# A change to a kernel

A Trainium2 kernel in raw Bass. Each change is traced through the code before it is run; then its result is given, and at the end why.

## The inputs

From the reference program:

~~~python
D_MODEL = 1024
BATCH = 1
SEQ = 128
DEPTH = 2
DEC_BATCH = 1
DEC_SEQ = 256
PAST_LEN = 128
GRID_W = 64
D_CONV = 512
CONV_K = 31
N_HEADS = 8
QK_NOPE = 64
QK_ROPE = 32
QK_DIM = QK_NOPE + QK_ROPE
V_DIM = 64
Q_LORA = 256
KV_LORA = 128
N_GROUPS = 4
EXPERTS_PER_GROUP = 4
N_EXPERTS = N_GROUPS * EXPERTS_PER_GROUP
TOP_K_IN_GROUP = 2
D_EXPERT = 256
ROPE_BASE = 10000.0
Q_BLOCK = 128
EPS = 1e-6
IN_W = 2 * D_CONV + Q_LORA + KV_LORA + QK_ROPE + 2 * D_MODEL
kernel_name = 'hybrid_conv_mla_hmoe_diffusion_step'
~~~

The reference program's inputs, by name, type and shape:

~~~text
x_prompt: float32 [1, 128, 1024]
x_sample: float32 [1, 256, 1024]
cache_ckv: float32 [1, 2, 128, 128]
cache_krope: float32 [1, 2, 128, 32]
c: float32 [1, 1024]
c_ctx: float32 [1024]
w_ada: float32 [2, 1024, 6144]
b_ada: float32 [2, 6144]
norm1: float32 [2, 1024]
w_in: float32 [2, 1024, 3488]
q_lora_norm: float32 [2, 256]
w_uq: float32 [2, 256, 768]
kv_lora_norm: float32 [2, 128]
w_ukv: float32 [2, 128, 1024]
q_norm: float32 [2, 96]
k_norm: float32 [2, 96]
w_o: float32 [2, 512, 1024]
conv_dw: float32 [2, 31, 512]
conv_dw_b: float32 [2, 512]
conv_ln_g: float32 [2, 512]
conv_ln_b: float32 [2, 512]
w_pw2: float32 [2, 512, 1024]
w_out: float32 [2, 1024, 1024]
norm2: float32 [2, 1024]
w_group: float32 [2, 1024, 4]
b_group: float32 [2, 4]
w_expert: float32 [2, 1024, 16]
b_expert: float32 [2, 16]
w1: float32 [2, 16, 1024, 256]
w3: float32 [2, 16, 1024, 256]
w2: float32 [2, 16, 256, 1024]
~~~

## The kernel

This version passes the check below. Parts that the changes do not touch are left out, as marked.

~~~python
from contextlib import ExitStack
import numpy as np
import concourse.bass as bass
from concourse import mybir
F32 = mybir.dt.float32
I32 = mybir.dt.int32
F32R = mybir.dt.float32r
ALU = mybir.AluOpType
ACT = mybir.ActivationFunctionType
AX_X = mybir.AxisListType.X
P = 128
LAYERS = 2
D = 1024
KD = D // P
CTX, LAT, PAST = 128, 256, 128
TOK = CTX + LAT
TT = TOK // P
# ... lines 18 to 24 left out
H, NOPE, ROPE, VD = 8, 64, 32, 64
QK = NOPE + ROPE
NF = ROPE // 4
QL, KVL = 256, 128
LAT_W = QL + KVL + ROPE
SMALL = 296
GROUPS, EPG = 4, 4
EXPERTS = GROUPS * EPG
FE = 256
# ... lines 34 to 39 left out
UNIT = 2048
SLOTS = 6
ADA_UNITS = 6 * D * KD // UNIT
ADA_FIRST = 2 * D * KD // UNIT
ADA_COLS = UNIT // KD
FIRST_STEPS = ADA_FIRST // 2
# ... lines 46 to 82 left out
PRE = [[e for e in pre_stream(l) if l < LAYERS - 1 or e[0] != "next"] for l in range(LAYERS)]
PRE_AT = [{e: n for n, e in enumerate(units)} for units in PRE]
PRE_UNITS = [len(units) for units in PRE]
PRE_BASE = [sum(PRE_UNITS[:l]) for l in range(LAYERS + 1)]
# ... lines 87 to 90 left out
SPLIT = [e for e in PRE[0] if e[0] in ("lat", "glu", "gate", "wo", "pw2", "wout")]
SPLIT_AT = {e: n for n, e in enumerate(SPLIT)}
PRE_SPLITS = len(SPLIT)
EARLY_SPLITS = SPLIT_AT[("wo", 0)]
MOE_PLACES = 4
def place_of(n):
    if SPLIT_AT[("gate", 0)] <= n < EARLY_SPLITS:
        return (n - SPLIT_AT[("gate", 0)]) % 2
    return (n - EARLY_SPLITS + 2) % 3 if n >= EARLY_SPLITS else n % 3
# ... lines 100 to 106 left out
_FIELDS = [("b_ada", 48), ("norm1", KD), ("norm2", KD), ("dw", KC * TAPS), ("dw_b", KC), ("ln_g", KC),
           ("ln_b", KC), ("q_lora", QL // P), ("kv_lora", 1), ("q_gain", 1), ("k_gain", 1),
           ("q_rope", ROPE), ("k_rope", ROPE),
           ("route_b", GROUPS + EXPERTS), ("route_w", KD * (GROUPS + EXPERTS)),
           ("cache_ckv", PAST), ("cache_kr", ROPE)]
FIELD = {}
NPAR = 0
for _n, _w in _FIELDS:
# ... lines 115 to 122 stand in the diff
CONV_GATES = [12, 8, 11, 8, 10, 5, 15, 15]
BACK_BANKS = (2, 3, 6, 7, 0, 1, 4, 5)
BACK_EARLY = 3
# ... lines 126 to 151 left out
SHIFT_ROWS = 32
# ... lines 153 to 185 left out
    def add(name, index, taker, bank=None):
# ... lines 187 to 190 left out
    add.next, add.banks = 0, ADA_BANK
# ... lines 192 to 224 left out
    add.next, add.banks = 0, ADA_BANK
# ... lines 226 to 254 left out
def build(nc, wpre, wmoe, x0, cond, par_in, const_in, x_out, ckv_out, kr_out):
    ctx = ExitStack()
    with ctx:
        def sem(name):
            return ctx.enter_context(nc.semaphore(name))
# ... lines 260 to 278 left out
        const = place("const", NCONST)
# ... lines 280 to 285 left out
        mod = v3(place("mod", 48 * 2), 48)
        amp = place("amp", 2 * KD * 2).rearrange("p (w c s) -> p w c s", w=2, c=KD)
        rs_at = region(Z_W)
        rs = place("rs", Z_W, at=rs_at)
        rms_flat = place("rms_rows", TT * P, F32R, at=rs_at)
# ... lines 291 to 300 left out
        rounds, before = counts[0:1, 0:LAYERS], counts[0:1, LAYERS:2 * LAYERS + 1]
        h_hi_at = region(KD * TOK)
        h_hi = v3(place("h_hi", KD * TOK, F32R, at=h_hi_at), KD)
        probsT = v3(place("probsT", TURNED * TOK, at=h_hi_at + 4 * (KD - TURNED) * TOK), TURNED)
        h_lo = v3(place("h_lo", KD * TOK, F32R), KD)
# ... lines 306 to 330 left out
        w_hi = [place(f"w_hi{n}", UNIT, F32R, at=places_at + 4 * 2 * UNIT * n) for n in range(2)]
        w_lo = [place(f"w_lo{n}", UNIT, F32R, at=places_at + 4 * (2 * n + 1) * UNIT) for n in range(2)]
# ... lines 333 to 338 left out
        shift_flat = place("shift_parts", KD * SHIFT_ROWS, F32R, at=work_at + 4 * TT * D)
# ... lines 340 to 356 left out
        hs = v3(place("hs", 2 * FE, at=gates_at + 4 * (KD * TOK + UNIT)), 2)
# ... lines 358 to 388 left out
        oh_r = v3(place("oh_r", (TT + 1) * 4, F32R), TT + 1)
# ... lines 390 to 420 left out
        ones = const[:, C_ONE:C_ONE + P]
        tri = const[:, C_TRI:C_TRI + P]
        slot_no = const[:, C_SLOT:C_SLOT + P]
        fold = const[:, C_FOLD:C_FOLD + QUAD]
        rope = const[:, C_ROPE:C_ROPE + 64].rearrange("p (t s a f) -> p t s a f", t=2, s=2, a=2)
        order4 = const[:, C_ORD:C_ORD + 4]
        def pf(name):
            a, b = FIELD[name]
            return par[:, a:b]
        route_w = pf("route_w").rearrange("p (c n) -> p c n", c=KD)
        dw = pf("dw").rearrange("p (c n) -> p c n", c=KC)
# ... lines 432 to 438 stand in the diff
        raw_used = sem("raw_used")
        set_up = sem("set_up")
# ... lines 441 to 447 left out
        split_hi = sem("split_hi")
# ... lines 449 to 459 left out
        h_hi_done = sem("h_hi_done")
# ... lines 461 to 468 left out
        layer_set = sem("layer_set")
# ... lines 470 to 473 left out
        lat_begun = sem("lat_begun")
# ... lines 475 to 477 left out
        h_ready = sem("h_ready")
# ... lines 479 to 517 left out
        def pre_slot(l, n):
            return (PRE_BASE[l] + n) % SLOTS
# ... lines 520 to 525 left out
        def turns_in(l, n):
            return 16 * ((PRE_BASE[l] + n) // SLOTS + 1)
# ... lines 528 to 552 left out
        def wait_made(eng, base, n):
            eng.wait_ge(split_lo, base + (n + 2))
        def make_hi(eng, l, base, use16, n):
            at = PRE_AT[l][SPLIT[n]]
            eng.wait_ge(w_landed[pre_slot(l, at)], use16 + turns_in(l, at))
            earlier = [m for m in range(EARLY_SPLITS if n >= EARLY_SPLITS else 0, n) if place_of(m) == place_of(n)]
            if earlier:
                eng.wait_ge(split_used, base + (earlier[-1] + 1))
            nc.scalar.activation(w_hi[place_of(n)], slot(pre_slot(l, at)), ACT.Copy).then_inc(split_hi, 1)
        def make_lo(eng, l, base, n):
            eng.wait_ge(split_hi, base + (n + 1))
            nc.vector.tensor_tensor(w_lo[place_of(n)], slot(pre_slot(l, PRE_AT[l][SPLIT[n]])),
                                    w_hi[place_of(n)].bitcast(F32), ALU.subtract).then_inc(split_lo, 1)
        def lower(out, whole, leading):
            return nc.vector.tensor_tensor(out, whole, leading.bitcast(F32), ALU.subtract)
        block = ctx.enter_context(nc.Block())
# ... lines 569 to 576 stand in the diff
                base = splits_before(sp, l, done)
                raw_base = PRE_BASE[l] - l * PRE_SPLITS
                def wait_read(n):
                    e = PRE[l][n]
                    if e in SPLIT_AT:
                        sp.wait_ge(split_lo, base + (SPLIT_AT[e] + 2))
                    else:
                        sp.wait_ge(raw_used, raw_base + sum(e not in SPLIT_AT for e in PRE[l][:n + 1]))
                for n in range(PRE_UNITS[l]):
                    if n >= SLOTS:
# ... lines 587 to 593 stand in the diff
                        at = moe_slot(l, m)
                        if layers_first and m < SLOTS:
                            wait_read(PRE_UNITS[l] - SLOTS + m)
                        else:
                            sp.wait_ge(split_lo, split_base + (PRE_SPLITS + m - SLOTS + 2))
                        sp.dma_start(slot(at), wmoe[l, pair, m]).then_inc(w_landed[at], 16)
# ... lines 600 to 602 left out
                sp.wait_ge(routed, l + 1)
                n = passes(sp, l)
                with sp.If(n > 1):
                    with sp.Fori(1, n) as p:
                        with sp.Fori(0, PAIRS) as pair:
                            experts(done + p * PAIRS + pair, pair)
                with sp.Else():
                    pass
            total = rounds_before(sp, LAYERS)
            for c in range(0, KD, 2):
                sp.wait_ge(x_moe, total * KD + (c + 2))
                sp.dma_start(x_out[:, c:c + 2, :], x[:, c:c + 2, :]).then_inc(x_stored, 16)
            sp.wait_ge(x_stored, 16 * KD // 2)
# ... lines 616 to 622 stand in the diff
                nc.gpsimd.memset(u[:, :, :], 0.0).then_inc(u_cleared, 1)
                wait_taken(pool, l, "latT", 2)
                pool.dma_start(ckv_out[l], ckvT[:, 0:CTX]).then_inc(ckv_stored, 16)
# ... lines 626 to 631 left out
                if l < LAYERS - 1:
                    pool.wait_ge(routed, l + 1)
                    pool.wait_ge(adaT_taken, batches_before(l, "late") + 1)
                    pool.dma_start(par, par_in[l + 1]).then_inc(par_loaded, 16)
        @block.tensor
        def _(pe):
            mm = nc.tensor.matmul
            held = []
            def first(ins):
                if held:
                    ins.then_inc(held.pop(0), 1)
                return ins
# ... lines 644 to 676 left out
            def ada_columns(batches):
                pe.wait_ge(ada_taken, batches)
                for c in range(2):
                    m = mm(ps[:, ADA_BANK, c * 32:(c + 1) * 32], ada_rows[:, c * P:(c + 1) * P], fold, start=True, stop=True)
                    if c == 0:
                        first(m)
                m.then_inc(adaT_full, 1)
            pe.wait_ge(loaded, 32)
            pe.wait_ge(condp_ready, 1)
            for l in range(LAYERS):
                done = rounds_before(pe, l)
                base = splits_before(pe, l, done)
                base16 = landed16(pe, done)
# ... lines 690 to 697 left out
                def raw_unit(kind, c):
                    at = PRE_AT[l][(kind, c)]
                    pe.wait_ge(w_landed[pre_slot(l, at)], base16 + turns_in(l, at))
                    return slot(pre_slot(l, at))
                def split_unit(kind, c, chunks, width=None):
                    n = SPLIT_AT[(kind, c)]
                    wait_made(pe, base, n)
                    used = chunks * width if width else UNIT
                    hi, lo = (v3(a[place_of(n)][:, 0:used], chunks) for a in (w_hi, w_lo))
# ... lines 707 to 745 left out
                def spread_root():
                    out = begin("spread")
                    pe.wait_ge(root_spread, l + 1)
                    for j in range(QUADS):
                        row = ident[:, QUAD * j:QUAD * j + 1].broadcast_to([P, P])
                        m = mm(out[:, j * QTOK:(j + 1) * QTOK], row, rs[:, 0:QTOK], start=(j == 0), stop=(j == QUADS - 1))
                    m.then_inc(psum_full, 1)
                def latent(c, outs):
                    if c < 2:
                        pe.wait_ge(lat_begun, l + 1)
                    else:
                        wait_made(pe, base, SPLIT_AT[("lat", c // 4)])
                    n = place_of(SPLIT_AT[("lat", c // 4)])
                    a = c % 4 * LAT_W
                    w = [(w_hi[n][:, a:a + LAT_W], w_lo[n][:, a:a + LAT_W])]
                    pe.wait_ge(h_ready, l * KD + (c + 1))
                    for t in range(TT):
                        m = split_product(outs[t][:, 0:LAT_W], pairs(h_hi, h_lo, KD, t * P, (t + 1) * P)[c:c + 1],
                                          w, start=(c == 0), stop=(c == KD - 1))
                        if c == KD - 1:
# ... lines 766 to 771 stand in the diff
                        wait_made(pe, base, n)
                    pe.wait_ge(h_ready, l * KD + (c + 1))
                    hi, lo = (v3(a[place_of(n)], KD)[:, c, :] for a in (w_hi, w_lo))
                    for half, out in enumerate(outs):
                        a, b = half * P, (half + 1) * P
                        m = split_product(out[:, 0:TOK], [(hi[:, a:b], lo[:, a:b])], pairs(h_hi, h_lo, KD, 0, TOK)[c:c + 1],
                                          start=(c == 0), stop=(c == KD - 1))
                        if c == KD - 1:
                            m.then_inc(psum_full, 1)
                    if c == KD - 1:
                        held.append(split_used)
# ... lines 783 to 803 stand in the diff
                            first_rows(b + 2, 0)
                            first_rows(b + 2, 1)
                else:
                    square_sum()
                    ada(PRE[l][0])
                    spread_root()
                    for e in PRE[l][1:ADA_AHEAD]:
                        ada(e)
                    outs = [begin("lat", t) for t in range(TT)]
# ... lines 813 to 822 left out
                for c in range(1, KC):
                    w = split_unit("glu", c, KD)
                    for half, name in enumerate(("glu_a", "glu_b")):
                        out = begin(name, c)
                        split_product(out[:, 0:TOK], w(half * P, (half + 1) * P), tokens).then_inc(psum_full, 1)
# ... lines 828 to 836 left out
                for j in range(2 * TT):
                    t, half = divmod(j, 2)
# ... lines 839 to 856 left out
                for c in range(KD):
                    w = split_unit("gate", c, KD)
                    for half in range(2):
                        out = begin("gate", 2 * c + half)
                        split_product(out[:, 0:TOK], w(half * P, (half + 1) * P), tokens).then_inc(psum_full, 1)
# ... lines 862 to 907 left out
                def wo_ahead(c):
                    n = SPLIT_AT[("wo", 0)]
                    hi, lo = (v3(a[place_of(n)], 4) for a in (w_hi, w_lo))
                    a, b = c * P, (c + 1) * P
                    if c == 0:
                        wait_made(pe, base, n)
# ... lines 914 to 919 left out
                hi, lo = (v3(a[place_of(n)], 4)[:, 3, :] for a in (w_hi, w_lo))
# ... lines 921 to 941 left out
                transposes(out, [shift_flat[:, b * P:(b + 1) * P].bitcast(F32) for b in range(2)]).then_inc(psum_full, 1)
# ... lines 943 to 984 left out
                for c in range(KD):
                    n, half = divmod(c, 2)
# ... lines 987 to 1079 left out
                def pair_round(i, leads, last):
# ... lines 1081 to 1083 left out
                    def up(e, half):
# ... lines 1085 to 1087 left out
                        if e == 0:
                            pe.wait_ge(hg_dve, i * QUARTERS + (2 * half + 2))
# ... lines 1090 to 1094 left out
                        hi, lo = v3(w_hi[m % MOE_PLACES], 4), v3(w_lo[m % MOE_PLACES], 4)
# ... lines 1096 to 1110 left out
                    def down(e):
# ... lines 1112 to 1116 left out
                        hi, lo = v3(w_hi[m % MOE_PLACES], 2), v3(w_lo[m % MOE_PLACES], 2)
# ... lines 1118 to 1189 left out
        def _(act):
            af = nc.scalar.activation
            count = [0]
            def chain(ins):
                count[0] += 1
                ins.then_inc(act_order, 1)
                act.wait_ge(act_order, count[0])
# ... lines 1197 to 1200 left out
            act.wait_ge(loaded, 32)
            af(cond_sb[:, :, :], cond_sb[:, :, :], ACT.Silu).then_inc(cond_ready, 1)
            act.wait_ge(set_up, 1)
            for l in range(LAYERS):
                done = rounds_before(act, l)
# ... lines 1206 to 1220 stand in the diff
                            act.wait_ge(x_moe, done * KD + (c + 1))
                            af(h[:, c, :], x[:, c, :], ACT.Square).then_inc(sq_ready, 1)
# ... lines 1223 to 1229 stand in the diff
                        act.wait_ge(xn_ready, l * KD + (c + 1))
                        for st, (a, b) in enumerate(((0, CTX), (CTX, TOK))):
# ... lines 1232 to 1237 stand in the diff
                norm()
                hi(3)
                for t in range(TT):
                    wait_full(act, l, "lat", t)
                    src = ps_of("lat", t)
# ... lines 1243 to 1248 stand in the diff
                for c in range(KC):
                    wait_full(act, l, "glu_b", c)
                    if c >= 2:
                        wait_taken(act, l, "glu_a", c - 2)
                    af(sig[:, c % 2, :], ps_of("glu_b", c)[:, 0:TOK], ACT.Sigmoid).then_inc(taken["act"], 1)
                    hi(4 + c)
                n_sq = 0
                for j in range(2 * TT):
                    t, half = divmod(j, 2)
# ... lines 1258 to 1267 left out
                for t in range(KT):
# ... lines 1269 to 1272 left out
                    af(k[:, t, :, 0:NOPE], src.rearrange("p (h d) -> p h d", h=H), ACT.Copy).then_inc(taken["act"], 1)
                    n_sq += 1
                    wait_full(act, l, "v", t)
                    af(v[:, t, :], ps_of("v", t), ACT.Copy).then_inc(taken["act"], 1)
# ... lines 1277 to 1300 left out
                def copy_pT(i):
# ... lines 1302 to 1305 left out
                    af(probsT[:, i % TURNED, 0:n], ps_of("pT", i)[:, 0:n], ACT.Copy).then_inc(taken["act"], 1)
                def oT_top(p):
                    wait_full(act, l, "oT", p)
                    af(oT_hi[:, p, :], ps_of("oT", p)[:, 0:TOK], ACT.Copy).then_inc(oT_hi_done, 1)
# ... lines 1310 to 1329 left out
                for c in range(KC):
                    af(cT_hi[:, c, 0:CTX], z[:, c, 0:CTX], ACT.Copy)
                    af(cT_hi[:, c, CTX:TOK], z[:, c, Z_LAT:Z_W], ACT.Copy).then_inc(cT_hi_done, 1)
# ... lines 1333 to 1336 left out
                af(srow, v3(ps_of("srow")[:, 0:2 * P], 2), ACT.Copy).then_inc(taken["act"], 1)
                for c in range(KD):
                    act.wait_ge(sum_raw, l * KD + (c + 1))
                    af(h_hi[:, c, :], gates[:, c, :], ACT.Copy).then_inc(sum_hi_done, 1)
# ... lines 1341 to 1344 left out
                def rows_top(c):
                    wait_full(act, l, "hrow", c)
                    af(hrow_hi[:, :, c * P:(c + 1) * P], v3(ps_of("hrow", c)[:, 0:TOK], TT), ACT.Copy).then_inc(hrow_hi_done, 1)
                for c in range(KD):
                    if 3 <= c < HROW_EARLY + 3:
                        rows_top(c - 3)
                    if c == KD - 1:
                        wait_full(act, l, "lrow")
                        af(lrow, ps_of("lrow")[:, 0:XW], ACT.Copy).then_inc(taken["act"], 1)
# ... lines 1354 to 1371 left out
                def sums_placed(i):
                    act.wait_ge(ind_full, i + 1)
                    af(places_sum, ps[:, 3, 0:PAIR * P], ACT.Copy).then_inc(ind_taken, 1)
                def make_hi_of(i):
                    mbase = act.snap(splits_before(act, l, i) + PRE_SPLITS)
                    m16 = act.snap(landed16(act, i))
                    def hi(m):
                        act.wait_ge(w_landed[moe_slot(l, m)], m16 + turns_in(l, PRE_UNITS[l] + m))
                        act.wait_ge(split_used, mbase + (m - MOE_PLACES + 1))
                        af(w_hi[m % MOE_PLACES], slot(moe_slot(l, m)), ACT.Copy).then_inc(split_hi, 1)
                    return hi
                def pair_round(i, last):
                    hi = make_hi_of(i)
                    nxt = act.snap(i + 1)
                    ex0 = act.snap(i * PAIR_EXPERTS)
                    def places(_):
                        for b in range(PAIR):
                            act.wait_ge(pickT_full, i * PAIR + (b + 1))
                            af(pickT[b], ps[:, 4 + b, 0:TOK], ACT.Copy).then_inc(pickT_taken, 1)
                    def silu(e):
# ... lines 1392 to 1396 left out
                        af(hs[:, e % 2, :], ps[:, 2 + e % 2, 0:FE], ACT.Silu, scale=cwg[:, e // EPG, EPG:EPG + 1]).then_inc(silu_done, 1)
                    def hT(e):
# ... lines 1399 to 1401 left out
                        af(hT_hi[:, e % 2, :, :], v3(ps[:, 6 + e % 2, 0:FE], 2), ACT.Copy).then_inc(hT_hi_done, 1)
                    def total(n):
                        b, half = divmod(n, 2)
# ... lines 1405 to 1408 left out
                        af(y_hi[b][:, half * 512:(half + 1) * 512], ps[:, half, :], ACT.Copy).then_inc(y_hi_done, 1)
# ... lines 1410 to 1416 left out
                with act.Fori(0, n) as p:
                    i0 = act.snap(done + p * PAIRS)
                    hi = make_hi_of(i0)
# ... lines 1420 to 1431 left out
        def _(dve):
            vt = nc.vector.tensor_tensor
            vs = nc.vector.tensor_scalar
            stt = nc.vector.scalar_tensor_tensor
            copy = nc.vector.tensor_copy
            count = [0]
            def mark(ins):
                count[0] += 1
                ins.then_inc(dve_order, 1)
                return count[0]
            def chain(ins):
                mark(ins)
                dve.wait_ge(dve_order, count[0])
# ... lines 1445 to 1448 left out
            mark(nc.vector.memset(eps[:, 0:1], EPS))
            mark(nc.vector.memset(eps[:, 1:2], EPS * QK))
            chain(nc.vector.memset(condp[:, :, :], 0.0))
            nc.vector.memset(before, 0).then_inc(set_up, 1)
# ... lines 1453 to 1459 stand in the diff
                copy(ada_rows, ps[:, ADA_BANK, 0:ADA_COLS]).then_inc(ada_taken, 1)
            def ada_finish(batches, out, bias, units):
                dve.wait_ge(adaT_full, batches)
                src = ps[:, ADA_BANK, 0:64].rearrange("p (c u s) -> p c u s", c=2, s=2)[:, :, 0:units, :]
                vt(out.rearrange("p (u c) s -> p c u s", c=2), src,
                   bias.rearrange("p (u c) -> p c u", c=2).unsqueeze(3).broadcast_to([P, 2, units, 2]), ALU.add
                   ).then_inc(adaT_taken, 1)
            def first_finish(b):
# ... lines 1468 to 1471 left out
                vt(out, src, bias.unsqueeze(3).broadcast_to([P, 2, 2, 2]), ALU.add).then_inc(adaT_taken, 1)
            dve.sem_inc(split_lo, 1)
            dve.sem_inc(x_moe, KD)
            for l in range(LAYERS):
                done = rounds_before(dve, l)
                base = splits_before(dve, l, done)
                def add_squares(c):
                    dve.wait_ge(sq_ready, l * 2 * KD + (KD + c + 1))
                    m = vt(rs[:, 0:TOK], h[:, 0, :] if c == 1 else rs[:, 0:TOK], h[:, c, :], ALU.add)
                    if c == KD - 2:
# ... lines 1482 to 1488 stand in the diff
                def first_gain(b):
# ... lines 1490 to 1509 stand in the diff
                else:
                    dve.wait_ge(adaT_taken, batches_before(l, "ada"))
                    gain(0, "norm1").then_inc(layer_set, 1)
                    root()
                    lat_part(0, 2 * LAT_W).then_inc(lat_begun, 1)
                def norm(below):
                    wait_full(dve, l, "spread")
                    for c in range(KD):
                        for st, (a, b) in enumerate(((0, CTX), (CTX, TOK))):
                            m = stt(h[:, c, a:b], x[:, c, a:b], amp[:, 0, c, st:st + 1], ps_of("spread")[:, a:b],
                                    ALU.mult, ALU.mult)
                        m.then_inc(xn_ready, 1)
                        if l > 0:
                            if c > 0:
                                below(c - 1)
                            if c == 1:
                                lat_part(2 * LAT_W, 4 * LAT_W).then_inc(split_lo, 1)
                            if c in (2, 4):
                                lo(c // 2)
                        elif c % 2:
                            if c == 1:
                                lat_part(0, 2 * LAT_W).then_inc(lat_begun, 1)
                            below(c - 1)
                            below(c)
                            if c == 1:
                                lat_part(2 * LAT_W, 4 * LAT_W).then_inc(split_lo, 1)
# ... lines 1536 to 1539 left out
                if l > 0:
                    dve.wait_ge(layer_set, FIRST_STEPS + l)
                def below(c):
                    dve.wait_ge(h_hi_done, l * KD + (c + 1))
                    for st, (a, b) in enumerate(((0, CTX), (CTX, TOK))):
                        m = stt(h_lo[:, c, a:b], h[:, c, a:b], mod[:, c, st:st + 1],
                                h_hi[:, c, a:b].bitcast(F32), ALU.add, ALU.subtract)
                        if c == KD - 1 and st == 0:
                            m.then_inc(taken["dve"], 1)
                    m.then_inc(h_ready, 1)
                norm(below)
# ... lines 1551 to 1556 stand in the diff
                    src = ps_of("lat", t)
                    vs(cq[:, t, :], src[:, 0:QL], lat_r[:, t:t + 1], None, ALU.mult)
                    vs(ckv[:, t, :], src[:, QL:QL + KVL], lat_r[:, 3 + t:4 + t], None, ALU.mult)
                    copy(kr[:, t, :], src[:, QL + KVL:QL + KVL + ROPE]).then_inc(taken["dve"], 1)
                mark(copy(kr[:, TT, :], pf("cache_kr")))
# ... lines 1562 to 1582 left out
                for c in range(KC):
# ... lines 1584 to 1589 left out
                    if c == LATT_AFTER:
                        mark(copy(ckvT[:, TOK:KEYS], pf("cache_ckv")))
                        for n in range(3):
                            wait_full(dve, l, "latT", n)
                            part = pf("q_lora")[:, n:n + 1] if n < 2 else pf("kv_lora")
                            dst = cqT[:, n, :] if n < 2 else ckvT[:, 0:TOK]
                            vs(dst, ps_of("latT", n)[:, 0:TOK], part, None, ALU.mult).then_inc(taken["dve"], 1)
# ... lines 1597 to 1602 left out
                def rotate(rows, tile):
                    part = rows[:, :, NOPE:QK].rearrange("p h (a s f) -> p h a s f", a=2, s=2)
# ... lines 1605 to 1629 left out
                vt(hs4, hs4, kr_ss.unsqueeze(2).broadcast_to([P, KT, H]), ALU.add).then_inc(head_summed, 1)
# ... lines 1631 to 1635 left out
                def gain_queries():
                    dve.wait_ge(dve_order, count[0])
                    part = q.rearrange("p t h d -> p (t h) d")[:, :, NOPE:QK]
                    mark(vt(part, part, bc_row(pf("q_rope"), TT * H), ALU.mult))
                def rotate_key_rows():
                    dve.wait_ge(qk_ready, l * 2 + 1)
                    chain(vt(krg, kr, bc_row(pf("k_rope"), KT), ALU.mult))
                    part = krg[:, 1:TT, :].rearrange("p t (a s f) -> p t a s f", a=2, s=2)
# ... lines 1644 to 1681 left out
                gain(1, "norm2").then_inc(gain2_ready, 1)
# ... lines 1683 to 1699 left out
                def lo_half(half):
                    n = EARLY_SPLITS
                    a, b = half * (UNIT // 2), (half + 1) * (UNIT // 2)
                    dve.wait_ge(split_hi, base + (n + 1))
# ... lines 1704 to 1733 left out
                shift2 = mod[:, 3 * KD:4 * KD, :]
                def lower_conv():
                    for c in range(KC):
                        dve.wait_ge(cT_hi_done, l * KC + (c + 1))
# ... lines 1738 to 1744 stand in the diff
                    lower(shift_parts[:, :, :, 2:6:3], by_quarter, shift_parts[:, :, :, 0:6:3]).then_inc(shift_split, 1)
                splits = iter(range(EARLY_SPLITS + 3, PRE_SPLITS))
                for c in range(KD):
# ... lines 1748 to 1754 left out
                def finish_sum(c):
                    dve.wait_ge(sum_hi_done, l * KD + (c + 1))
                    lower(h_lo[:, c, :], gates[:, c, :], h_hi[:, c, :]).then_inc(merged, 1)
# ... lines 1758 to 1774 left out
                for c in range(KD):
# ... lines 1776 to 1790 left out
                    for st, (a, b) in enumerate(((0, CTX), (CTX, TOK))):
                        m = vs(xa[:, c, a:b], x[:, c, a:b], amp[:, 1, c, st:st + 1], None, ALU.mult)
# ... lines 1793 to 1795 left out
                            lo(n)
                            break
                mark(copy(prev[0:1, :], before[0:1, l:l + 1]))
# ... lines 1799 to 1805 stand in the diff
                for t in range(1, TT):
                    mark(copy(top[:, t, :, 3:6:2], rms[:, t:t + 1].unsqueeze(2).broadcast_to([P, QUADS, 2])))
                dve.wait_ge(dve_order, count[0])
                mark(lower(top[:, 0, :, 1], rms[:, 0:1].broadcast_to([P, QUADS]), top[:, 0, :, 0]))
                mark(lower(top[:, 1:TT, :, 4], rms[:, 1:TT].unsqueeze(2).broadcast_to([P, TT - 1, QUADS]), top[:, 1:TT, :, 3]))
                def b4(a):
                    return a.unsqueeze(2).broadcast_to([P, TT, 4])
                def one_hot(dst, src, m):
                    chain(vt(tie, src, b4(m), ALU.is_ge))
                    chain(stt(tie, tie, -8.0, order4.unsqueeze(1).broadcast_to([P, TT, 4]), ALU.mult, ALU.add))
# ... lines 1816 to 1826 left out
                one_hot(oh_r[:, 0:TT, :], g_lg, best).then_inc(onehot_ready, 1)
# ... lines 1828 to 1890 left out
                def make_lo_of(i):
                    mbase = dve.snap(splits_before(dve, l, i) + PRE_SPLITS)
                    def lo(m):
                        dve.wait_ge(split_hi, mbase + (m + 1))
                        lower(w_lo[m % MOE_PLACES], slot(moe_slot(l, m)), w_hi[m % MOE_PLACES]).then_inc(split_lo, 1)
                    return lo
                def pair_round(i, pair, last):
# ... lines 1898 to 1919 left out
                    def total(n):
                        b, half = divmod(n, 2)
                        dve.wait_ge(y_hi_done, i * (2 * PAIR) + (n + 1))
                        lo512, hi512 = half * 512, (half + 1) * 512
                        lower(y_lo[b][:, lo512:hi512], ps[:, half, :], y_hi[b][:, lo512:hi512]).then_inc(y_dve, 1)
# ... lines 1925 to 1957 left out
def _pre_units(w, l):
# ... lines 1959 to 1961 left out
    latent = _fold(w_in[:, i0:i3], LAT_W).reshape(P, 2, 4 * LAT_W)
    ukv = w["w_ukv"][l].reshape(KVL, H, NOPE + VD)
    ukv = np.concatenate([ukv[:, :, :NOPE].reshape(KVL, -1), ukv[:, :, NOPE:].reshape(KVL, -1)], axis=1)
    by = {"lat": np.concatenate([_unit(latent[:, n]) for n in range(2)]), "glu": _fold(glu, 256),
          "gate": _fold(w_in[:, i3:], 256), "uq": _unit(_fold(w["w_uq"][l], H * QK)[0]), "ukv": _unit(ukv),
          "pw2": _fold(w["w_pw2"][l], 512), "wo": _fold(w["w_o"][l], 512), "wout": _fold(w["w_out"][l], 256),
          "ada": _fold(w["w_ada"][l], ADA_COLS), "first": _fold(w["w_ada"][l], ADA_COLS),
          "late": _fold(w["w_ada"][l], ADA_COLS), "next": _fold(w["w_ada"][(l + 1) % LAYERS], ADA_COLS)}
    return np.stack([by[kind][n] for kind, n in PRE[l]])
# ... lines 1971 to 1976 left out
def _columns(a):
    return a.reshape(-1, P).T
def _params(w, l):
# ... lines 1980 to 1982 left out
    parts = {
        "b_ada": np.concatenate([_columns(w["b_ada"][l])[:, 16:], _columns(w["b_ada"][(l + 1) % LAYERS])[:, :16]], axis=1),
        "norm1": _columns(w["norm1"][l]), "norm2": _columns(w["norm2"][l]),
        "dw": w["conv_dw"][l].reshape(TAPS, KC, P).transpose(2, 1, 0).reshape(P, -1),
        "dw_b": _columns(w["conv_dw_b"][l]), "ln_g": _columns(w["conv_ln_g"][l]), "ln_b": _columns(w["conv_ln_b"][l]),
        "q_lora": _columns(w["q_lora_norm"][l]), "kv_lora": _columns(w["kv_lora_norm"][l]),
        "q_gain": head_gain(w["q_norm"][l]), "k_gain": head_gain(w["k_norm"][l]),
        "q_rope": row(w["q_norm"][l][NOPE:]), "k_rope": row(w["k_norm"][l][NOPE:]),
        "route_b": row(np.concatenate([w["b_group"][l], w["b_expert"][l]])),
        "route_w": route.reshape(KD, P, NR).transpose(1, 0, 2).reshape(P, -1),
# ... lines 1993 to 2000 stand in the diff
    c[:, C_SLOT:C_SLOT + P] = np.arange(P)
    c[:, C_FOLD:C_FOLD + QUAD] = np.arange(P)[:, None] % QUAD == np.arange(QUAD)
    freqs = (np.float32(10000.0) ** (-np.arange(NF, dtype=np.float32) / np.float32(NF))).astype(np.float32)
    n = np.arange(LAT)
    ang = np.stack([(n // GRID_W).astype(np.float32)[:, None] * freqs, (n % GRID_W).astype(np.float32)[:, None] * freqs], 1)
    table = np.stack([np.cos(ang), np.sin(ang)], 1).reshape(2, P, 2 * 2 * NF)
    c[:, C_ROPE:C_ROPE + 64] = table.transpose(1, 0, 2).reshape(P, 64)
    c[:, C_ORD:C_ORD + 4] = np.arange(4)
    return c
def kernel(**inputs):
    import concourse.bacc as bacc
    from concourse.bass_utils import run_bass_kernel_spmd
    w = {n: np.asarray(a) for n, a in inputs.items()}
    tokens = np.concatenate([w["x_prompt"][0], w["x_sample"][0]], axis=0)
    arrays = {
        "wpre": np.concatenate([_pre_units(w, l) for l in range(LAYERS)]),
        "wmoe": np.stack([_moe_units(w, l) for l in range(LAYERS)]),
# ... lines 2018 to 2024 stand in the diff
    outs = [("x_out", (P, KD, TOK)), ("ckv_out", (LAYERS, P, CTX)), ("kr_out", (LAYERS, CTX, ROPE))]
    args += [nc.dram_tensor(n, s, F32, kind="ExternalOutput").ap() for n, s in outs]
# ... lines 2027 to 2030 left out
~~~

## The check

Each version is built for the chip and then run in the instruction-level simulator with its race detector on. The run must end, and the outputs must be finite and agree with the reference within bounds. A version can fail by a data race, a semaphore race, a deadlock, NaN or inf, wrong values, a read of memory that it has not written, or a refusal by the build. The simulator fills memory that was never written with NaN and refuses most reads of bytes that still belong to an earlier tile.

## Change 1, to the kernel above

~~~diff
--- before.py
+++ after.py
@@ -115,8 +115,9 @@
     FIELD[_n] = (NPAR, NPAR + _w)
     NPAR += _w
 NR = GROUPS + EXPERTS
-C_ID, C_ONE, C_TRI, C_SLOT, C_FOLD, C_ROPE, C_ORD, C_ADA = 0, 128, 256, 384, 512, 544, 544 + 64, 544 + 68
-NCONST = C_ADA + 16
+C_FOLD, C_ADA, C_NORM, C_ID, C_ONE, C_TRI, C_SLOT, C_ROPE, C_ORD = 0, 32, 48, 56, 184, 312, 440, 568, 632
+NCONST = C_ORD + 4
+C_EARLY = C_TRI
 QUAD = 32
 QUADS = P // QUAD
 CONV_GLU = [6, 10, 10, 4]
@@ -432,7 +433,10 @@
         def slot(s, n=1):
             return ring[:, s * UNIT:(s + n) * UNIT]
         loaded = sem("loaded")
-        x_loaded = sem("x_loaded")
+        x_loaded = [sem(f"x_loaded{n}") for n in range(2)]
+        const_loaded = sem("const_loaded")
+        lat_landed = sem("lat_landed")
+        lat_hi = sem("lat_hi")
         u_cleared = sem("u_cleared")
         par_loaded = sem("par_loaded")
         w_landed = [sem(f"w_landed{s}") for s in range(SLOTS)]
@@ -569,8 +573,9 @@
         @block.sync
         def _(sp):
             sp.dma_start(cond_sb[:, :, :], cond).then_inc(loaded, 16)
-            sp.dma_start(const[:, :], const_in).then_inc(loaded, 16)
-            sp.dma_start(x[:, :, :], x0).then_inc(x_loaded, 16)
+            sp.dma_start(const[:, 0:C_EARLY], const_in[:, 0:C_EARLY]).then_inc(loaded, 16)
+            for a in (0, KD // 2):
+                sp.dma_start(x[:, a:a + KD // 2, :], x0[:, a:a + KD // 2, :]).then_inc(x_loaded[a // (KD // 2)], 16)
             sp.wait_ge(set_up, 1)
             for l in range(LAYERS):
                 done = rounds_before(sp, l)
@@ -587,7 +592,12 @@
                         wait_read(n - SLOTS)
                     elif l > 0:
                         sp.wait_ge(split_lo, base + (n - SLOTS + 2))
-                    sp.dma_start(slot(pre_slot(l, n)), wpre[PRE_BASE[l] + n]).then_inc(w_landed[pre_slot(l, n)], 16)
+                    into, unit = slot(pre_slot(l, n)), wpre[PRE_BASE[l] + n]
+                    if l == 0 and PRE[l][n] == ("lat", 0):
+                        sp.dma_start(into[:, 0:2 * LAT_W], unit[:, 0:2 * LAT_W]).then_inc(lat_landed, 16)
+                        sp.dma_start(into[:, 2 * LAT_W:4 * LAT_W], unit[:, 2 * LAT_W:4 * LAT_W]).then_inc(w_landed[pre_slot(l, n)], 16)
+                        continue
+                    sp.dma_start(into, unit).then_inc(w_landed[pre_slot(l, n)], 16)
                 def experts(i, pair, layers_first=False):
                     split_base = splits_before(sp, l, i)
                     for m in range(PAIR_UNITS):
@@ -616,7 +626,9 @@
             sp.wait_ge(ckv_stored, 32 * LAYERS)
         @block.gpsimd
         def _(pool):
+            pool.wait_ge(lat_landed, 16)
             pool.dma_start(par, par_in[0]).then_inc(par_loaded, 16)
+            pool.dma_start(const[:, C_EARLY:NCONST], const_in[:, C_EARLY:NCONST]).then_inc(const_loaded, 16)
             for l in range(LAYERS):
                 pool.wait_ge(sq_ready, l * 2 * KD + KD)
                 settle(pool)
@@ -766,6 +778,24 @@
                             m.then_inc(psum_full, 1)
                     if c % 4 == 3:
                         held.append(split_used)
+                def first_latents(outs):
+                    n = place_of(SPLIT_AT[("lat", 0)])
+                    def parts(c, hs, ws, start):
+                        for t in range(TT):
+                            m = mm(outs[t][:, 0:LAT_W], hs[:, c, t * P:(t + 1) * P], ws[n][:, c * LAT_W:(c + 1) * LAT_W],
+                                   start=(start and c == 0), stop=False)
+                            if held:
+                                first(m)
+                    pe.wait_ge(lat_hi, 1)
+                    for c in range(2):
+                        pe.wait_ge(h_hi_done, c + 1)
+                        parts(c, h_hi, w_hi, True)
+                    pe.wait_ge(lat_begun, 1)
+                    for c in range(2):
+                        parts(c, h_hi, w_lo, False)
+                    for c in range(2):
+                        pe.wait_ge(h_ready, c + 1)
+                        parts(c, h_lo, w_hi, False)
                 def first_glu(c, outs):
                     n = SPLIT_AT[("glu", 0)]
                     if c == 0:
@@ -783,21 +813,22 @@
                 if l == 0:
                     square_sum()
                     first_rows(0, 0)
+                    spread_root()
                     first_rows(0, 1)
-                    spread_root()
                     ada_columns(1)
                     outs = [begin("lat", t) for t in range(TT)]
                     glus = [begin(name, 0) for name in ("glu_a", "glu_b")]
                     for b in range(FIRST_STEPS):
-                        latent(2 * b, outs)
                         if b == 0:
+                            first_latents(outs)
                             first_rows(1, 0)
                             first_rows(1, 1)
-                        elif b < FIRST_STEPS - 1:
-                            ada_columns(b + 2)
-                        latent(2 * b + 1, outs)
-                        if b == 0:
                             ada_columns(2)
+                        else:
+                            latent(2 * b, outs)
+                            if b < FIRST_STEPS - 1:
+                                ada_columns(b + 2)
+                            latent(2 * b + 1, outs)
                         first_glu(2 * b, glus)
                         first_glu(2 * b + 1, glus)
                         if b < FIRST_STEPS - 2:
@@ -1206,15 +1237,19 @@
                 base = splits_before(act, l, done)
                 base16 = landed16(act, done)
                 af(lat_r[:, 0:1], eps[:, 0:1], ACT.Sqrt)
-                act.wait_ge(x_loaded, 16)
                 def hi(n):
                     make_hi(act, l, base, base16, n)
+                def lat_half(half):
+                    a, b = half * 2 * LAT_W, (half + 1) * 2 * LAT_W
+                    return af(w_hi[place_of(0)][:, a:b], slot(pre_slot(0, PRE_AT[0][("lat", 0)]))[:, a:b], ACT.Copy)
                 def norm():
                     if l > 0:
                         act.wait_ge(split_used, base)
                         hi(0)
                     if l == 0:
                         for c in range(0, KD, 2):
+                            if c % (KD // 2) == 0:
+                                act.wait_ge(x_loaded[c // (KD // 2)], 16)
                             af(h[:, c, :], x[:, c, :], ACT.Square).then_inc(sq_ready, 1 if c < KD - 2 else KD // 2 + 1)
                     else:
                         for c in range(KD):
@@ -1223,7 +1258,11 @@
                     wait_full(act, l, "ss", 0)
                     af(rs[:, 0:QTOK], ps_of("ss", 0)[:, 0:QTOK], ACT.Sqrt, bias=eps[:, 0:1],
                        scale=1.0 / D).then_inc(taken["act"], 1)
-                    hi(1 if l > 0 else 0)
+                    if l > 0:
+                        hi(1)
+                    else:
+                        act.wait_ge(lat_landed, 16)
+                        lat_half(0).then_inc(lat_hi, 1)
                     for c in range(KD):
                         if l > 0 and c == 0 or l == 0 and c % 2 == 0:
                             act.wait_ge(layer_set, c // 2 + 1 if l == 0 else FIRST_STEPS + l)
@@ -1232,6 +1271,8 @@
                             m = af(h_hi[:, c, a:b], h[:, c, a:b], ACT.Identity, bias=mod[:, c, st:st + 1], scale=1.0)
                         m.then_inc(h_hi_done, 1)
                         if l == 0 and c == 1:
+                            act.wait_ge(w_landed[pre_slot(0, PRE_AT[0][("lat", 0)])], base16 + turns_in(0, PRE_AT[0][("lat", 0)]))
+                            lat_half(1).then_inc(split_hi, 1)
                             hi(1)
                         if c == 3:
                             hi(2)
@@ -1243,6 +1284,7 @@
                     for n, (a, b) in enumerate(((0, QL), (QL, QL + KVL), (QL + KVL, QL + KVL + ROPE))):
                         dst = lat_ss[:, n * 3 + t:n * 3 + t + 1] if n < 2 else kr_ss[:, t:t + 1]
                         af(unused[:, t * LAT_W + a:t * LAT_W + b], src[:, a:b], ACT.Square, accum_out=dst)
+                act.wait_ge(par_loaded, l * 16 + 16)
                 chain(af(unused[:, TT * LAT_W:TT * LAT_W + ROPE], pf("cache_kr"), ACT.Square, accum_out=kr_ss[:, TT:TT + 1]))
                 af(lat_r[:, 0:3], lat_ss[:, 0:3], ACT.Sqrt, bias=eps[:, 0:1], scale=1.0 / QL)
                 af(lat_r[:, 3:6], lat_ss[:, 3:6], ACT.Sqrt, bias=eps[:, 0:1], scale=1.0 / KVL).then_inc(lat_rms, 1)
@@ -1453,7 +1495,7 @@
             dve.wait_ge(loaded, 32)
             dve.wait_ge(cond_ready, 1)
             copy(condp[:, :, COND_AT:COND_AT + 2], cond_sb[:, :, :]).then_inc(condp_ready, 1)
-            mark(vs(oh_r[:, TT, :], const[:, 0:GROUPS], 0.0, None, ALU.mult))
+            mark(vs(oh_r[:, TT, :], const[:, C_ID:C_ID + GROUPS], 0.0, None, ALU.mult))
             rewind()
             def ada_copy(batches):
                 dve.wait_ge(ada_full, batches)
@@ -1482,7 +1524,8 @@
                         m.then_inc(sums_ready, 1)
                     else:
                         chain(m)
-                dve.wait_ge(par_loaded, l * 16 + 16)
+                if l > 0:
+                    dve.wait_ge(par_loaded, l * 16 + 16)
                 def gain(which, name, a=0, b=KD):
                     return stt(amp[:, which, a:b, :], mod[:, 24 * which + 8 + a:24 * which + 8 + b, :], 1.0,
                                pf(name)[:, a:b].unsqueeze(2).broadcast_to([P, b - a, 2]), ALU.add, ALU.mult)
@@ -1490,20 +1533,27 @@
                     ada_copy(b + 1)
                     first_finish(b)
                     dve.wait_ge(adaT_taken, b + 1)
-                    gain(0, "norm1", 2 * b, 2 * b + 2).then_inc(layer_set, 1)
+                    part = slice(2 * b, 2 * b + 2)
+                    stt(amp[:, 0, part, :], mod[:, 8 + 2 * b:10 + 2 * b, :], 1.0,
+                        const[:, C_NORM:C_NORM + KD][:, part].unsqueeze(2).broadcast_to([P, 2, 2]), ALU.add, ALU.mult
+                        ).then_inc(layer_set, 1)
                     dve.wait_ge(layer_set, b + 1)
                 def lo(n):
                     make_lo(dve, l, base, n)
                 def lat_part(a, b):
-                    dve.wait_ge(split_hi, base + 1)
+                    if l == 0 and a == 0:
+                        dve.wait_ge(lat_hi, 1)
+                    else:
+                        dve.wait_ge(split_hi, base + 1)
                     return lower(w_lo[place_of(0)][:, a:b], slot(pre_slot(l, PRE_AT[l][SPLIT[0]]))[:, a:b],
                                  w_hi[place_of(0)][:, a:b])
                 def root():
                     wait_taken(dve, l, "ss", 0)
                     nc.vector.reciprocal(rs[:, 0:QTOK], rs[:, 0:QTOK]).then_inc(root_spread, 1)
                 if l == 0:
-                    dve.wait_ge(x_loaded, 16)
                     for c in range(1, KD, 2):
+                        if c % (KD // 2) == 1:
+                            dve.wait_ge(x_loaded[c // (KD // 2)], 16)
                         vt(h[:, c, :], x[:, c, :], x[:, c, :], ALU.mult).then_inc(sq_odd, 1)
                     root()
                     first_gain(0)
@@ -1551,6 +1601,9 @@
                 if l > 0:
                     below(KD - 1)
                 lo(3)
+                if l == 0:
+                    dve.wait_ge(par_loaded, 16)
+                    dve.wait_ge(const_loaded, 16)
                 dve.wait_ge(lat_rms, l + 1)
                 chain(nc.vector.reciprocal(lat_r, lat_r))
                 for t in range(TT):
@@ -1738,7 +1791,7 @@
                         lower(cT_lo[:, c, 0:CTX], z[:, c, 0:CTX], cT_hi[:, c, 0:CTX])
                         m = lower(cT_lo[:, c, CTX:TOK], z[:, c, Z_LAT:Z_W], cT_hi[:, c, CTX:TOK])
                     m.then_inc(conv_act, 1)
-                    chain(vs(shift_flat, const[:, 0:KD * SHIFT_ROWS], 0.0, None, ALU.mult))
+                    chain(vs(shift_flat, const[:, C_ID:C_ID + KD * SHIFT_ROWS], 0.0, None, ALU.mult))
                     by_quarter = shift2.rearrange("p (j b) s -> p j b s", b=2)
                     chain(copy(shift_parts[:, :, :, 0:6:3], by_quarter))
                     mark(copy(shift_parts[:, :, :, 1:6:3], by_quarter))
@@ -1799,7 +1852,7 @@
                 wait_taken(dve, l, "ss", 1)
                 mark(nc.vector.reciprocal(inv, rms))
                 mark(nc.vector.reciprocal(cwr[:, :, EPG], rms))
-                mark(vs(rms_flat, const[:, 0:TT * P], 0.0, None, ALU.mult))
+                mark(vs(rms_flat, const[:, C_ID:C_ID + TT * P], 0.0, None, ALU.mult))
                 dve.wait_ge(dve_order, count[0])
                 top = rms_rows.rearrange("p t (j n) -> p t j n", j=QUADS)
                 mark(copy(top[:, 0, :, 0:3:2], rms[:, 0:1].unsqueeze(2).broadcast_to([P, QUADS, 2])))
@@ -1993,8 +2046,10 @@
         "cache_ckv": w["cache_ckv"][0, l].T, "cache_kr": w["cache_krope"][0, l],
     }
     return np.concatenate([parts[n] for n, _ in _FIELDS], axis=1)
-def _constants():
-    c = np.zeros((P, C_ADA), np.float32)
+def _constants(w):
+    c = np.zeros((P, NCONST), np.float32)
+    c[:, C_ADA:C_ADA + 2 * ADA_FIRST] = _columns(w["b_ada"][0])[:, 0:2 * ADA_FIRST]
+    c[:, C_NORM:C_NORM + KD] = _columns(w["norm1"][0])
     c[:, C_ID:C_ID + P] = np.eye(P)
     c[:, C_ONE:C_ONE + P] = 1.0
     c[:, C_TRI:C_TRI + P] = np.triu(np.ones((P, P)), 1)
@@ -2018,7 +2073,7 @@
         "x0": np.ascontiguousarray(tokens.reshape(TOK, KD, P).transpose(2, 1, 0)),
         "cond": np.ascontiguousarray(np.stack([_columns(w["c_ctx"]), _columns(w["c"][0])], axis=2)),
         "par_in": np.stack([_params(w, l) for l in range(LAYERS)]),
-        "const_in": np.concatenate([_constants(), _columns(w["b_ada"][0])[:, :16]], axis=1),
+        "const_in": _constants(w),
     }
     nc = bacc.Bacc("TRN2", target_bir_lowering=False, num_devices=1)
     args = [nc.dram_tensor(n, a.shape, F32, kind="ExternalInput").ap() for n, a in arrays.items()]
~~~

### Trace

1. Hunks in order.
- Constants: new order FOLD 0, ADA 32, NORM 48, ID 56, ONE 184, TRI 312, SLOT 440, ROPE 568, ORD 632; NCONST 636, C_EARLY 312.
- Semaphores: `x_loaded` becomes two; `const_loaded`, `lat_landed`, `lat_hi` are new.
- SP: loads only const 0:312 and x in two halves; layer 0 `("lat", 0)` is loaded in two pieces of 832 columns.
- Pool: waits `lat_landed`, then loads par, then const 312:636.
- PE: `first_latents`; `spread_root` moves between `first_rows(0, 0)` and `first_rows(0, 1)`; chunks 0 and 1 are done together.
- ACT: x waits per half, `lat_half(0)` and `lat_half(1)`, a par wait before `cache_kr`.
- DVE: the par wait moves later for layer 0, `first_gain` reads C_NORM, `lat_part` waits `lat_hi`, zeroing reads start at C_ID.
- Host: `_constants(w)` fills ADA and NORM.

2. Do the fields tile the tensor? 0+32, +16=48, +8=56, +128=184, +128=312, +128=440, +128=568, +64=632, +4=636. There is no overlap. ADA_FIRST = 2*1024*8/2048 = 8, so 16 bias columns go to 32:48, and norm1 gives 8 columns at 48:56. The host array has 636 columns, and both DMAs slice it identically. The line that binds `ident` is left out; nothing printed shows it at a literal 0.

3. Early const readers. `loaded` reaches 32 from cond and the early part, two DMAs, and PE and DVE wait for 32, the full sum. `fold`, `ones`, ID, ADA and NORM lie below 312. The `oh_r` zeroing reads 56:60. `shift_flat` reads 56:312 (8*32 = 256 columns), all early. `rms_flat` reads 56:440, which reaches into TRI, so it needs the late part loaded even though it multiplies by 0.0. DVE executes `dve.wait_ge(const_loaded, 16)` after `lo(3)` in layer 0, long before that line, so it reads loaded bytes. ROPE and ORD are read by DVE in `rotate` and `one_hot`, also later. A PE use of `tri` is not printed; the one-hots reach other engines through `onehot_ready`, which DVE raises after its wait.

4. x halves. ACT takes c=0,2,4,6 and waits x_loaded[0] at c=0 and x_loaded[1] at c=4. DVE takes c=1,3,5,7, where c%4==1 holds at 1 and 5, the two semaphores again. Later DVE reads of even chunks in `norm` follow both of its waits. `sq_ready` still ends at 1+1+1+5 = 8, which Pool awaits.

5. par in layer 0. Who reads it before the new waits? `first_gain` used norm1 and now reads const. The first bias keeps its ADA columns; the body of `first_finish` is left out. ACT's `cache_kr` read follows `act.wait_ge(par_loaded, l * 16 + 16)`. DVE's copy of `cache_kr` comes after its own wait. Can the second par DMA satisfy the wait for 16? Pool issues it after `routed` 1, which DVE gives after `lat_rms`, which ACT raises after its par wait. The 16 can come only from the first load. In layer 1 both waits are for 32, as counted.

6. Pool start. `pool.wait_ge(lat_landed, 16)` depends on SP reaching lat 0. The position of lat 0 in the stream is left out, but SP before it could wait only for raw readers or splits. `first_rows` does not visibly need par or late const. No printed path makes lat 0 wait for Pool.

7. Split lat unit. LAT_W = 416, so the pieces are 0:832 and 832:1664. Columns 1664:2048 of the slot stay unloaded. Does anything read them? `hi(0)`, the full-width copy, now runs only for l > 0; `lat_half` reads 0:832 and 832:1664; neither `lat_part` call goes past 4*LAT_W. PE's last column for c=3 is 3*416+416 = 1664. The unloaded columns are never touched. `w_landed` for the slot gets exactly 16 from the second piece, so `turns_in` still counts correctly.

8. Split counts. `split_hi` becomes 1 through `lat_half(1)`, then `hi(1)` makes it 2. `split_lo` is 1 from `sem_inc`, then 2 after `lat_part(2 * LAT_W, 4 * LAT_W)`. The first lower waits `lat_hi`, which ACT raises after `lat_landed`, so raw and high bytes are both ordered. Slot reuse waits `split_lo` 2; DVE has by then seen `lat_hi` and `split_hi`, covering both ACT reads.

9. `spread_root` moved. It waits `root_spread` 1. DVE calls `root()` before `first_gain(0)`, and root needs `ss` taken by ACT, which follows `square_sum`. None of these needs `first_rows(0, 1)`. The printed order of ss, spread, lat completions on `psum_full` is kept, provided `first_rows` leaves that semaphore alone (left out; it serves ADA_BANK). The pending held increment stays for `first_rows(0, 1)` or a later matmul: late at worst, still issued.

10. `first_latents` as a circle? PE waits `lat_hi` 1 (ACT before its chunk loop), then `h_hi_done` 1 and 2. ACT needs `layer_set` 1 and `xn_ready` 1, 2. DVE gives `layer_set` from `first_gain(0)`, fed by `ada_columns(1)`, already issued on PE. DVE raises `xn_ready` 2 before its c==1 block. That block does `lat_part(0,...)`, giving `lat_begun`, then `below(0)` and `below(1)`, giving `h_ready` 1 and 2. PE then issues rows for batch 1 and `ada_columns(2)`. Could DVE demand batch 1 before `below(1)`? The printed c==1 sequence has no such call; lines 1536 to 1539 come after it. The second `lat_part` needs `split_hi` 1, which ACT gives after c==1 without PE. The chain closes.

11. PSUM in `first_latents`. For c=0 each of three outs gets start once; c=1 and the other passes add. A 416-column fp32 output takes 1664 bytes, and `begin` gives each its own output. The Trainium skill's PSUM page says `first_mm` clears the whole bank's bits on the quadrants the matmul writes; the starts come first within each output, so no partial sum is lost. The terms are h_hi*w_hi, h_hi*w_lo, h_lo*w_hi for both chunks; `latent(2)` continues with start False. `h_lo` is read only after `h_ready`, and `w_lo` 0:832 after `lat_begun`. ACT writing w_hi 832:1664 meanwhile is disjoint.

12. Trips. b=0: latents 0,1, rows 1, columns 2, glu 0,1, rows 2. b=1: latent 2, columns 3, latent 3, glu 2,3, rows 3. b=2: latent 4, columns 4, latent 5, glu 4,5. b=3: latents 6,7, glu 6,7. Batches 1 to 4 are each done once. `held` pops one semaphore per matmul and collides with no other then_inc in `parts`.

13. Operands: the `first_gain` slice of const is [P,2] broadcast to [P,2,2], matching amp and mod. ACT copies go SBUF to SBUF, and Pool only issues a DMA, so each is legal.

14. Weighing: no fault follows from printed lines. The riskiest new access is the late const and par region; `dve.wait_ge(const_loaded, 16)` and the two par waits close it. The residue is left-out readers of par, `ident` and late const. A pass is forecast.

Verdict before the run: it passes the check (chance of passing: 85 in 100).

### Result

The version passed the check. It also gave the right result on a Trainium2 chip.

## Why change 1 passed

A near version failed with a semaphore race:

~~~text
SemaphoreRace: DVE (I-9346) waits for semaphore $101 x_loaded >= 16, which can be met by SP (I-130) (incremented it to 16) and also by SP (I-131) (incremented it to 32): on hardware the wait may pass after either.
~~~

From that version to this one:

~~~diff
--- before.py
+++ after.py
@@ -434,5 +434,5 @@
             return ring[:, s * UNIT:(s + n) * UNIT]
         loaded = sem("loaded")
-        x_loaded = sem("x_loaded")
+        x_loaded = [sem(f"x_loaded{n}") for n in range(2)]
         const_loaded = sem("const_loaded")
         lat_landed = sem("lat_landed")
@@ -576,5 +576,5 @@
             sp.dma_start(const[:, 0:C_EARLY], const_in[:, 0:C_EARLY]).then_inc(loaded, 16)
             for a in (0, KD // 2):
-                sp.dma_start(x[:, a:a + KD // 2, :], x0[:, a:a + KD // 2, :]).then_inc(x_loaded, 16)
+                sp.dma_start(x[:, a:a + KD // 2, :], x0[:, a:a + KD // 2, :]).then_inc(x_loaded[a // (KD // 2)], 16)
             sp.wait_ge(set_up, 1)
             for l in range(LAYERS):
@@ -1250,5 +1250,5 @@
                         for c in range(0, KD, 2):
                             if c % (KD // 2) == 0:
-                                act.wait_ge(x_loaded, 16 if c == 0 else 32)
+                                act.wait_ge(x_loaded[c // (KD // 2)], 16)
                             af(h[:, c, :], x[:, c, :], ACT.Square).then_inc(sq_ready, 1 if c < KD - 2 else KD // 2 + 1)
                     else:
@@ -1554,5 +1554,5 @@
                     for c in range(1, KD, 2):
                         if c % (KD // 2) == 1:
-                            dve.wait_ge(x_loaded, 16 if c == 1 else 32)
+                            dve.wait_ge(x_loaded[c // (KD // 2)], 16)
                         vt(h[:, c, :], x[:, c, :], x[:, c, :], ALU.mult).then_inc(sq_odd, 1)
                     root()
~~~

The easiest place to break was the load of x in two DMAs. The near version gave both the same semaphore, with waits for 16 and then 32. Its message says DVE's wait for `x_loaded >= 16` can be met by SP (I-130) or by SP (I-131). The rule comes from the message, and the Trainium skill's DMA page supports it: up to 16 SDMA engines each add 1 as they finish, and two DMAs in flight on one semaphore can fill each other's count. A count of 16 therefore does not prove that `x[:, 0:4, :]` has landed.

Here the loads increment `x_loaded[a // (KD // 2)]`, so each semaphore receives 16 from one DMA only. ACT waits for semaphore 0 at c=0 and semaphore 1 at c=4; DVE does so at c=1 and c=5. Every wait for 16 needs the full count of its own half.

The split of `("lat", 0)` follows the same form: `lat_landed` for columns 0:832, `w_landed` for 832:1664. `loaded` is shared by two DMAs, but the printed waits ask for 32, the sum of both. The late constants have `const_loaded`, and DVE waits for it before `rms_flat` reads const 56:440.

The trace in hindsight. The forecast was right. Step 4 decided the place that broke the near version: it paired each half of x with its own semaphore, though it did not state why a shared count would race. Step 3 covered the shared `loaded` by noting that 32 is the full sum, and step 7 the split unit. One clause is false: step 6 says that before lat 0 SP could wait only for raw readers or splits, but the printed `sp.wait_ge(set_up, 1)` also comes first. DVE raises `set_up` after its memsets, before its first printed wait on a load, so the step's conclusion stands. Steps 2, 5, 6, 9 and 10 leaned on left-out lines: the binding of `ident`, the bodies of `first_finish` and `first_rows`, the place of lat 0 in the stream, and lines 1536 to 1539. The pass settles these for the simulator, and the right result on the chip agrees.

To carry over. When one DMA is split into several whose parts are awaited separately, check that each part has its own semaphore, or that every increment a wait does not count is ordered after that wait or after the increments it counts.
